# A change to a kernel

A Trainium2 kernel in Tile. Each change is traced through the code before it is run; then its result is given, and at the end why.

## The inputs

From the reference program:

~~~python
D_MODEL = 1024
BATCH = 1
SEQ = 256
DEPTH = 4
DEC_BATCH = 1
DEC_SEQ = 64
PAST_LEN = 256
CHUNK = 64
N_MIXERS = 3
N_RET = (DEPTH + 2) // 3
N_POOL = (DEPTH + 1) // 3
N_ATT = DEPTH // 3
D_FF = 2816
EPS = 1e-6
RET_HEADS = 4
RET_DK = D_MODEL // RET_HEADS
RET_DV = 2 * D_MODEL // RET_HEADS
ROPE_BASE = 10000.0
POOL_WINDOWS = (2, 4, 8, 16)
POOL_GROUPS = 4
POOL_GC = D_MODEL // POOL_GROUPS
POOL_BUF = 15
ATT_HEADS = 16
ATT_HD = D_MODEL // ATT_HEADS
LEFT_CHUNKS = 8
BAND_ROWS = LEFT_CHUNKS * CHUNK
REL_MIN = -(CHUNK - 1)
REL_MAX = 256
REL_SIZE = REL_MAX - REL_MIN + 1
NEG_INF = -1e30
kernel_name = 'hybrid_streaming_encoder_step'
F32 = jnp.float32
_drawn_inputs = setup_inputs
def setup_inputs(seed: int = 0) -> dict:
    key = jax.random.key(seed)
    ks = jax.random.split(key, 26)
    def nrm(k, shape, scale):
        return jax.random.normal(k, shape, F32) * scale
    wc = min(BAND_ROWS, PAST_LEN)
    d = D_MODEL
    return {
        'x_prompt': nrm(ks[0], (BATCH, SEQ, d), 1.0),
        'x_sample': nrm(ks[1], (DEC_BATCH, DEC_SEQ, d), 1.0),
        'c_prompt': nrm(ks[2], (BATCH, d), 1.0),
        'c_sample': nrm(ks[3], (DEC_BATCH, d), 1.0),
        'state_ret': nrm(ks[4], (N_RET, DEC_BATCH, RET_HEADS, RET_DK, RET_DV), 0.5),
        'state_pool': nrm(ks[5], (N_POOL, DEC_BATCH, POOL_BUF, d), 1.0),
        'cache_att_k': nrm(ks[6], (N_ATT, DEC_BATCH, wc, ATT_HEADS, ATT_HD), 1.0),
        'cache_att_v': nrm(ks[7], (N_ATT, DEC_BATCH, wc, ATT_HEADS, ATT_HD), 1.0),
        'norm_g': 1.0 + nrm(ks[8], (DEPTH, 3, d), 0.02),
        'ada_w': nrm(ks[9], (DEPTH, d, 9 * d), 0.5 * d ** -0.5),
        'ada_b': nrm(ks[10], (DEPTH, 9 * d), 0.02),
        'ffn1_w_in': nrm(ks[11], (DEPTH, d, 2 * D_FF), d ** -0.5),
        'ffn1_w_out': nrm(ks[12], (DEPTH, D_FF, d), D_FF ** -0.5),
        'ffn2_w_in': nrm(ks[13], (DEPTH, d, 2 * D_FF), d ** -0.5),
        'ffn2_w_out': nrm(ks[14], (DEPTH, D_FF, d), D_FF ** -0.5),
        'ret_w_in': nrm(ks[15], (N_RET, d, 6 * d), d ** -0.5),
        'ret_w_out': nrm(ks[16], (N_RET, 2 * d, d), (2 * d) ** -0.5),
        'ret_gn_g': 1.0 + nrm(ks[17], (N_RET, RET_HEADS, RET_DV), 0.02),
        'pool_w': nrm(ks[18], (N_POOL, POOL_GROUPS, POOL_GC, POOL_GC), POOL_GC ** -0.5),
        'pool_b': nrm(ks[19], (N_POOL, d), 0.02),
        'pool_scale': 1.0 + nrm(ks[20], (N_POOL, d), 0.02),
        'att_w_qkv': nrm(ks[21], (N_ATT, d, 3 * d), d ** -0.5),
        'att_w_o': nrm(ks[22], (N_ATT, d, d), d ** -0.5),
        'att_q_g': 1.0 + nrm(ks[23], (N_ATT, ATT_HD), 0.02),
        'att_k_g': 1.0 + nrm(ks[24], (N_ATT, ATT_HD), 0.02),
        'att_rel_bias': nrm(ks[25], (N_ATT, ATT_HEADS, REL_SIZE), 0.5),
    }
def setup_inputs(seed=0):
    import zlib
    import numpy as np
    out = dict(_drawn_inputs(seed))
    spreads = {}
    factors = {'cache_att_k': 2.8, 'ret_gn_g': 8.0, 'pool_b': 4.746, 'pool_scale': 8.0, 'att_q_g': 8.0}
    for name, (base, spread) in spreads.items():
        noise = np.random.default_rng([zlib.crc32(name.encode()), seed]).standard_normal(out[name].shape)
        drawn = base * np.exp(spread * noise) if base else spread * noise
        out[name] = __import__('jax').numpy.asarray(drawn.astype(out[name].dtype))
    for name, factor in factors.items():
        out[name] = (out[name] * factor).astype(out[name].dtype)
    return out
~~~

## The kernel

This version passes the check below. Parts that the changes do not touch are left out, as marked.

~~~python
import heapq
from collections import deque
from contextlib import ExitStack
import numpy as np
import concourse.bass as bass
import concourse.tile as tile
from concourse import mybir
from concourse._compat import with_exitstack
F32 = mybir.dt.float32
F32R = mybir.dt.float32r
I32 = mybir.dt.int32
AF = mybir.ActivationFunctionType
ALU = mybir.AluOpType
AX = mybir.AxisListType
PSUM = bass.MemoryType.PSUM
P = 128
D = 1024
KT = D // P
NP_, NS = 256, 64
NT = NP_ + NS
SEQS = ((0, NP_), (NP_, NT))
TOKT = ((0, 128), (128, 256), (256, 320))
NB = NT + 2
NPOOL = NB + 16
DEPTH = 4
DFF = 2816
FT = DFF // P
EPS = 1e-6
RH, RDK, RDV = 4, 256, 512
WINDOWS = (2, 4, 8, 16)
NBUF = 15
NPAIR = 8
HD = 64
REL_MIN, REL_MAX = -63, 256
NEG = -1e30
GAMMA = [1.0 - 2.0 ** (-5.0 - h) for h in range(RH)]
SUBS = []
for _i in range(DEPTH):
    SUBS += [("ffn1", _i), (("ret", "pool", "att")[_i % 3], _i), ("ffn2", _i)]
PE_STEP = 1
ROOM_IN = {"ffn": 0.3, "ret": 0.2, "poo": 0.0, "att": 0.0}
ROOM_OUT = {"ffn": 0.6, "ret": 0.5, "poo": 0.0, "att": 0.3}
AHEAD = 3
NRAW = 6
NTWIN, NWIDE = 24, 2
NSPLIT = AHEAD + 1
def sub_tiles(kind, layer):
# ... lines 48 to 58 left out
    elif kind == "ret":
        for h in range(RH):
            for base, n, w in ((0, 2, RDK), (D, 2, RDK), (2 * D, 4, RDV), (4 * D, 4, RDV)):
                for m in range(n):
                    for kt in range(KT):
                        out.append(("ret_w_in", j, kt, base + h * w + m * P))
        out += [("ret_w_out", j, kt, m * P) for m, kt in out_order(4 * RH, 12)]
    elif kind == "pool":
        for g in range(4):
            for kt in range(2):
                for m in range(2):
                    out.append(("pool_w", (j, g), kt, m * P))
    else:
        for hp, part in att_columns():
            for base in ((0, D), (2 * D,))[part]:
                for kt in range(KT):
                    out.append(("att_w_qkv", j, kt, base + hp * P))
        out += [("att_w_o", j, kt, m * P) for m, kt in out_order(NPAIR, 6)]
    return out
def out_order(nk, early):
    out = [(m, kt) for kts in (range(early), range(early, nk)) for m in range(4) for kt in kts]
    return out + [(m, kt) for m in range(4, KT) for kt in range(nk)]
def att_columns():
    late = (NPAIR - 3, NPAIR - 2, NPAIR - 1)
    out = [(0, 0), (1, 0), (0, 1), (1, 1)]
    for hp in range(2, NPAIR):
        out += [(hp, 0)] if hp in late else [(hp, 0), (hp, 1)]
    return out + [(hp, 1) for hp in late]
def chunk_starts(subs):
    starts, n = [], 0
    for kind, layer in subs:
        starts.append(n)
        n += len(sub_tiles(kind, layer)) // 8
    return starts, n
def ada_plan(subs):
    starts, total = chunk_starts(subs)
    due, room = {}, [0.0] * total
    for n, (kind, layer) in enumerate(subs):
# ... lines 97 to 117 left out
    at = 1.0
    for i, v in enumerate(on_pe):
        rest = min((due[u] - 2 - at) / (KT / PE_STEP * (k + 1)) for k, u in enumerate(on_pe[i:]))
        for kt in range(0, KT, PE_STEP):
            plan.setdefault(int(at), []).append(("a", v, kt))
            at += max(0.0, rest)
    return plan
def ada_layout(subs):
    return {v: what for todo in ada_plan(subs).values() for what, v, _ in todo} | {0: "a", 1: "a"}
class Consts:
    def __init__(self):
        self.at, self.parts, self.n = {}, [], 0
    def add(self, name, a):
        a = np.asarray(a, np.float32).reshape(P, -1)
        self.at[name] = (self.n, self.n + a.shape[1])
        self.parts.append(a)
        self.n += a.shape[1]
def constants():
    c = Consts()
    c.add("ident", np.eye(P))
    blk = np.zeros((P, 2))
    blk[:64, 0] = 1.0
    blk[64:, 1] = 1.0
    c.add("blk", blk)
    c.add("ones", np.ones((P, 1)))
    own = (np.arange(P) >= NP_ - NPOOL + P) & (np.arange(P) < NT - NPOOL + P)
    c.add("own", own)
    c.add("rest", ~own)
    return c
# ... lines 147 to 178 left out
CONSTS, TABLES = constants(), tables()
class Stream:
    def __init__(self, k, subs):
        self.k, self.nc = k, k.nc
        self.plan = ada_plan(subs)
# ... lines 184 to 196 left out
        self.chunk, self.pos = -1, 8
        for _ in range(NRAW):
            self.load()
    def load(self):
        if self.next_load >= len(self.units):
            return
        u = self.units[self.next_load]
        self.next_load += 1
        t = self.k.raw.tile([P, 1024], F32, tag="raw", name="raw")
        src = self.k.wmain[u[1]] if u[0] == "m" else self.k.wada[u[1], u[2]]
        self.nc.sync.dma_start(out=t, in_=src)
        self.loaded.append((u, t))
    def take(self, u):
        got, t = self.loaded.popleft()
        assert got == u, (got, u)
        return t
    def split_hi(self, c):
        if c < self.total:
            t = self.take(("m", c))
            hi = self.k.split.tile([P, 1024], F32R, tag="hi", name="hi")
            self.nc.scalar.activation(out=hi, in_=t, func=AF.Copy)
            self.split_t[c] = [hi, t]
    def split_lo(self, c):
        if c < self.total:
            hi, t = self.split_t[c]
            lo = self.k.split.tile([P, 1024], F32R, tag="lo", name="lo")
            self.nc.vector.tensor_tensor(out=lo, in0=t, in1=hi.bitcast(F32), op=ALU.subtract)
            self.load()
            self.split_t[c][1] = lo
    def next_tile(self):
        return self.next_tiles(1)
    def next_tiles(self, n):
        if self.pos == 8:
            self.split_t.pop(self.chunk, None)
            self.chunk += 1
            self.pos = 0
            self.split_hi(self.chunk + AHEAD)
            self.k.tick()
            for what, v, i in self.plan.get(self.chunk, []):
                if what == "a":
                    self.k.ada_pe(v, range(i, i + PE_STEP))
        elif self.pos == 4:
            self.k.tick()
            self.split_lo(self.chunk + AHEAD)
            for what, v, i in self.plan.get(self.chunk, []):
                if what == "d":
                    self.k.ada_dve(v, i)
        hi, lo = self.split_t[self.chunk]
        s = slice(self.pos * P, (self.pos + n) * P)
        self.pos += n
        return hi[:, s], lo[:, s]
class Kernel:
    def __init__(self, ctx, tc, a, subs):
        self.tc, self.nc, self.a = tc, tc.nc, a
        self.subs = subs
        self.wmain, self.wada = a["wmain"], a["wada"]
        self.now, self.queued, self.queue = 0, 0, []
        self.rx_at = 0
        self.unfinished = None
        one = self.one = ctx.enter_context(tc.tile_pool(name="one", bufs=1))
        self.raw = ctx.enter_context(tc.tile_pool(name="raw", bufs=NRAW))
        self.split = ctx.enter_context(tc.tile_pool(name="split", bufs=NSPLIT))
        self.mod = ctx.enter_context(tc.tile_pool(name="mod", bufs=4))
        self.small = ctx.enter_context(tc.tile_pool(name="small", bufs=2))
        self.twin = ctx.enter_context(tc.tile_pool(name="twin", bufs=NTWIN))
        self.wide = ctx.enter_context(tc.tile_pool(name="wide", bufs=NWIDE))
        self.mm = ctx.enter_context(tc.tile_pool(name="mm", bufs=2, space=PSUM))
        self.wk = ctx.enter_context(tc.tile_pool(name="wk", bufs=3, space=PSUM))
        self.adap = ctx.enter_context(tc.tile_pool(name="adap", bufs=1, space=PSUM))
        def load(name, shape):
            t = one.tile(shape, F32, tag=name, name=name)
            self.nc.sync.dma_start(out=t, in_=a[name])
            return t
        nc = self.nc
        self.ct = load("ct", [P, KT, 2])
        self.x = load("xt", [P, KT, NT])
        self.norm_g = load("norm_gt", [P, 3 * DEPTH, KT, 1])
        self.ada_b = load("ada_bt", [P, 9 * DEPTH, KT, 1])
        cst = load("cst", [P, CONSTS.n])
        self.ident, self.blk, self.ones = cst[:, 0:P], cst[:, P:P + 2], cst[:, P + 2:P + 3]
        self.own, self.rest = cst[:, P + 3:P + 4], cst[:, P + 4:P + 5]
        def load_late():
            tab = load("tab", [P, TABLES.n])
            self.vecs = load("vecs", [P, 52])
            def const(name, *dims):
                lo, hi = TABLES.at[name]
                ap = tab[:, lo:hi]
                return ap.rearrange("p (a b) -> p a b", b=dims[1]) if dims else ap
            self.cos, self.sin = const("cos"), const("sin")
            self.dec, self.kdec = const("dec", RH, 256), const("kdec", RH, 3)
            self.qdec = const("qdec", RH, NS)
        self.load_late = load_late
        self.cb = one.tile([P, 2, D], F32, tag="cb", name="cb")
        self.junk = one.tile([P, D], F32, tag="junk", name="junk")
        self.xh = one.tile([P, KT, NPOOL], F32R, tag="xh", name="xh")
        self.xl = one.tile([P, KT, NPOOL], F32R, tag="xl", name="xl")
        self.rx = one.tile([P, NPOOL], F32, tag="rx", name="rx")
        self.acc = one.tile([P, 384], F32, tag="acc", name="acc")
        self.cpad = one.tile([P, KT, 32], F32, tag="cpad", name="cpad")
# ... lines 296 to 300 left out
    def mm3(self, out, hi, lo, xh, xl, start, stop):
        t = self.nc.tensor
        t.matmul(out=out, lhsT=hi, rhs=xh, start=start, stop=False)
        t.matmul(out=out, lhsT=hi, rhs=xl, start=False, stop=False)
        t.matmul(out=out, lhsT=lo, rhs=xh, start=False, stop=stop)
    def banks(self):
        return self.mm.tile([P, 2, 512], F32, tag="mm", name="mm")
    def bank(self):
        return self.banks()[:, 0]
    def four_banks(self):
        t = (self.banks(), self.banks())
        return [t[i % 2][:, i // 2] for i in range(4)]
    def twins(self, name, dt=F32, n=2):
        return self.twin.tile([P, n, NB], dt, tag="twin", name=name)
    def single(self, name):
        return self.wide.tile([P, NT], F32, tag="wide", name=name)
    def parts(self, src):
        t = self.twins("part", F32R)
        hi, lo = t[:, 0, 0:NT], t[:, 1, 0:NT]
        self.nc.scalar.activation(out=hi, in_=src, func=AF.Copy)
        self.nc.vector.tensor_tensor(out=lo, in0=src, in1=hi.bitcast(F32), op=ALU.subtract)
        return hi, lo
    def parts_later(self, src, done):
        t = self.twins("part", F32R)
        hi, lo = t[:, 0, 0:NT], t[:, 1, 0:NT]
        self.nc.scalar.activation(out=hi, in_=src, func=AF.Copy)
        def rest():
            self.nc.vector.tensor_tensor(out=lo, in0=src, in1=hi.bitcast(F32), op=ALU.subtract)
            done((hi, lo))
        self.at(1, rest)
    def rsqrt(self, m, n):
        v = self.nc.vector
        y = self.small.tile([P, n], F32, tag=f"y{n}", name="y")
        hm = self.small.tile([P, n], F32, tag=f"hm{n}", name="hm")
        t = self.small.tile([P, n], F32, tag=f"nt{n}", name="nt")
# ... lines 336 to 342 left out
        return y
    def at(self, delay, f):
        self.queued += 1
        heapq.heappush(self.queue, (self.now + delay, self.queued, f))
    def after_norm(self, delay, f):
        self.at(max(delay, self.rx_at - self.now), f)
    def tick(self):
        self.now += 1
        while self.queue and self.queue[0][0] <= self.now:
            heapq.heappop(self.queue)[2]()
    def flush(self):
        while self.queue:
            heapq.heappop(self.queue)[2]()
    def ada_pe(self, v, kts):
        nc = self.nc
        for kt in kts:
            if kt == 0:
                self.ada_ps = self.adap.tile([P, 256], F32, tag="ada", name="ada")
            t = self.stream.take(("a", v, kt))
            for j in range(4):
                nc.tensor.matmul(out=self.ada_ps[32 * j:32 * j + 32, :], lhsT=self.cpad[:, kt, :],
                                 rhs=t[:, 256 * j:256 * j + 256], start=kt == 0, stop=kt == KT - 1)
            self.stream.load()
        if kts[-1] == KT - 1:
            tr = self.small.tile([P, KT, 32], F32, tag="adat", name="adat", bufs=1)
            nc.vector.transpose(out=tr.rearrange("p t s -> p (t s)"), in_=self.ada_ps)
            o = self.mod.tile([P, KT, 2], F32, tag=f"mod{v % 3}", name="mod")
            self.ada_end(v, o, tr[:, :, 0:2])
    def ada_dve(self, v, i):
        nc = self.nc
        if i == 0:
            self.modv[v] = self.mod.tile([P, KT, 2], F32, tag=f"mod{v % 3}", name="mod")
        t = self.stream.take(("d", v, i))
        for s in range(2):
            nc.vector.scalar_tensor_tensor(out=self.junk, in0=t, scalar=1.0, in1=self.cb[:, s], op0=ALU.mult,
                                           op1=ALU.mult, accum_out=self.modv[v][:, i, s:s + 1])
        self.stream.load()
        if i == KT - 1:
            self.ada_end(v, self.modv[v], self.modv[v])
    def ada_end(self, v, o, src):
        tt = self.nc.vector
        n, what = divmod(v, 3)
        dims = [P, KT, 2]
        tt.tensor_tensor(out=o, in0=src, in1=self.ada_b[:, v].to_broadcast(dims), op=ALU.add)
        kind = self.subs[n][0]
        if what == 1:
            tt.scalar_tensor_tensor(out=o, in0=o, scalar=1.0, in1=self.norm_g[:, n].to_broadcast(dims),
                                    op0=ALU.add, op1=ALU.mult)
        elif what == 2 and kind in ("ffn1", "ffn2"):
            tt.tensor_scalar(out=o, in0=o, scalar1=0.5, scalar2=None, op0=ALU.mult)
        self.modv[v] = o
    def operand_hi(self, n, t):
        g = self.modv[3 * n + 1]
        for s, (b, e) in enumerate(SEQS):
            self.nc.scalar.activation(out=self.xh[:, t, b:e], in_=self.x[:, t, b:e], func=AF.Copy,
                                      scale=g[:, t, s:s + 1])
    def operand_lo(self, n, t):
        g = self.modv[3 * n + 1]
        for s, (b, e) in enumerate(SEQS):
            self.nc.vector.scalar_tensor_tensor(
                out=self.xl[:, t, b:e], in0=self.x[:, t, b:e], scalar=g[:, t, s:s + 1],
                in1=self.xh[:, t, b:e].bitcast(F32), op0=ALU.mult, op1=ALU.subtract)
    def square(self, t):
        sq = self.acc if t == 0 else self.single("sq")
        self.nc.scalar.activation(out=sq[:, 0:NT], in_=self.x[:, t, :], func=AF.Square)
        return sq
    def add_square(self, t, sq):
        if t:
            self.nc.vector.tensor_tensor(out=self.acc[:, 0:NT], in0=self.acc[:, 0:NT], in1=sq[:, 0:NT], op=ALU.add)
    def shift_columns(self, n):
        nc = self.nc
        b = self.modv[3 * n]
        nc.scalar.activation(out=self.xh[:, :, NT:NB], in_=b, func=AF.Copy)
        nc.vector.tensor_tensor(out=self.xl[:, :, NT:NB], in0=b, in1=self.xh[:, :, NT:NB].bitcast(F32), op=ALU.subtract)
    def rstd(self, cols):
        ps = self.wk.tile([P, 512], F32, tag="wk", name="stat")
        for k, (b, e) in enumerate(cols):
            self.nc.tensor.matmul(out=ps[:, k:k + 1], lhsT=self.acc[:, b:e], rhs=self.ones, start=True, stop=True)
        m = self.small.tile([P, 3], F32, tag="m3", name="m3")
        self.nc.vector.tensor_scalar(out=m, in0=ps[:, 0:3], scalar1=1.0 / D, scalar2=EPS, op0=ALU.mult, op1=ALU.add)
        return self.rsqrt(m, 3)
    def begin(self):
        nc = self.nc
        st = {}
        def stat():
            st["y"] = self.rstd(tuple((P * k, P * k + P) for k in range(3)))
        def spread():
            y = st["y"]
            ps = self.wk.tile([P, 512], F32, tag="wk", name="rps")
            for k, (b, e) in enumerate(TOKT):
                nc.tensor.matmul(out=ps[:, b:e], lhsT=y[:, k:k + 1].to_broadcast([P, P]), rhs=self.ident[:, 0:e - b],
                                 start=True, stop=True)
            nc.vector.tensor_copy(out=self.rx[:, 0:NT], in_=ps[:, 0:NT])
        self.at(5, stat)
        self.at(8, spread)
        self.rx_at = self.now + 8
    def residual(self, n, m, ps, gain=None):
        nc = self.nc
        self.finish_operand()
        g = self.modv[3 * n + 2] if gain is None else gain
        for s, (b, e) in enumerate(SEQS):
            nc.vector.scalar_tensor_tensor(out=self.x[:, m, b:e], in0=ps[:, b:e], scalar=g[:, m, s:s + 1],
                                           in1=self.x[:, m, b:e], op0=ALU.mult, op1=ALU.add)
        self.after_residual(n, m)
# ... lines 447 to 452 left out
        def rest():
            self.operand_lo(n + 1, m)
            self.add_square(m, sq)
# ... lines 456 to 460 left out
    def finish_operand(self):
        f, self.unfinished = self.unfinished, None
        if f is not None:
            f()
    def project(self, ps, ncol=NB):
        for kt in range(KT):
            hi, lo = self.stream.next_tile()
            self.mm3(ps[:, 0:ncol], hi, lo, self.xh[:, kt, 0:ncol], self.xl[:, kt, 0:ncol], kt == 0, kt == KT - 1)
    def normed(self, ps):
        n = ps.shape[1]
        t = self.twins("twin", n=n)
        self.nc.vector.tensor_tensor(out=t, in0=ps[:, :, 0:NB],
                                     in1=self.rx[:, None, 0:NB].to_broadcast([P, n, NB]), op=ALU.mult)
        return [t[:, i] for i in range(n)]
    def shifted(self, t, func=AF.Identity):
        for s, (b, e) in enumerate(SEQS):
            self.nc.scalar.activation(out=t[:, b:e], in_=t[:, b:e], func=func, bias=t[:, NT + s:NT + s + 1])
        return t
    def ffn(self, n):
        nc = self.nc
        hid = []
        def evac(ps):
            g, u = self.normed(ps)
            self.shifted(g, AF.Silu)
            self.shifted(u)
            self.at(2, lambda: combine(g[:, 0:NT], u[:, 0:NT]))
        def combine(g, u):
            nc.vector.tensor_tensor(out=u, in0=u, in1=g, op=ALU.mult)
            self.parts_later(u, hid.append)
        self.begin()
        for m in range(FT):
            ps = self.banks()
            for kt in range(KT):
                for i in range(2):
                    hi, lo = self.stream.next_tile()
                    self.mm3(ps[:, i, 0:NB], hi, lo, self.xh[:, kt, 0:NB], self.xl[:, kt, 0:NB], kt == 0, kt == KT - 1)
            self.after_norm(1, lambda ps=ps: evac(ps))
        for m in range(KT):
            po = self.bank()
            for kt in range(FT):
                hi, lo = self.stream.next_tile()
                if m == 0 and kt == 0:
                    if n + 1 < len(self.subs):
                        self.shift_columns(n + 1)
                if kt >= len(hid):
                    self.flush()
                h, l = hid[kt]
                self.mm3(po[:, 0:NT], hi, lo, h, l, kt == 0, kt == FT - 1)
            self.residual(n, m, po)
    def retention(self, n, layer):
        nc, a, j = self.nc, self.a, layer // 3
        with self.tc.tile_pool(name=f"ret{n}", bufs=2) as rp:
            y1 = [None] * (4 * RH)
            self.begin()
            for h in range(RH):
                self.retention_head(rp, j, h, y1)
            self.out_projection(n, 4 * RH, 12, y1)
    def retention_head(self, rp, j, h, y1):
        nc, a = self.nc, self.a
        q, k, v, g, o, on = [], [], [], [], [], []
        vt = rp.tile([P, 3, RDV], F32, tag="vt", name="vt", bufs=1)
        kd = rp.tile([P, 3, RDK], F32, tag="kd", name="kd", bufs=1)
        sd = rp.tile([P, 448], F32, tag="sd", name="sd", bufs=1)
        qd = rp.tile([P, 2, NS], F32, tag="qd", name="qd", bufs=1)
        mv = self.small.tile([P, 3, 2], F32, tag="mv", name="mv")
        def wk():
            return self.wk.tile([P, 512], F32, tag="wk", name="wk")
        def linear(ps, dst):
            dst += [self.shifted(t) for t in self.normed(ps)]
        def gated(ps):
            g.extend(self.shifted(t, AF.Silu) for t in self.normed(ps))
        def rotate(z):
            z0, z1 = (t[:, 0:NT] for t in z)
            r = self.twins("rot")
            r0, r1 = r[:, 0, 0:NT], r[:, 1, 0:NT]
            v_ = nc.vector.tensor_tensor
            v_(out=r0, in0=z0, in1=self.cos, op=ALU.mult)
            v_(out=r1, in0=z1, in1=self.sin, op=ALU.mult)
            v_(out=r0, in0=r0, in1=r1, op=ALU.subtract)
            v_(out=z0, in0=z0, in1=self.sin, op=ALU.mult)
            v_(out=z1, in0=z1, in1=self.cos, op=ALU.mult)
            v_(out=r1, in0=z0, in1=z1, op=ALU.add)
            z[:] = [r0, r1]
        def halves(t):
            return ((0, P, 0),) if t < 2 else ((0, NS, 0), (0, NS, NS))
        def k_rows(ts):
            ps = wk()
            for i, t in enumerate(ts):
                b, e = TOKT[t]
                for d in range(2):
                    nc.tensor.transpose(out=ps[0:e - b, 256 * i + P * d:256 * i + P * d + P], in_=k[d][:, b:e],
                                        identity=self.ident)
            for i, t in enumerate(ts):
                for b, e, o in halves(t):
                    nc.scalar.activation(out=kd[o:o + e, t, :], in_=ps[b:e, 256 * i:256 * i + 256], func=AF.Copy,
                                         scale=self.kdec[b:e, h, t:t + 1])
        def v_rows(t):
            b, e = TOKT[t]
            ps = wk()
            for i in range(4):
                nc.tensor.transpose(out=ps[0:e - b, P * i:P * i + P], in_=v[i][:, b:e], identity=self.ident)
            for b, e, o in halves(t):
                nc.scalar.activation(out=vt[o:o + e, t, :], in_=ps[b:e, :], func=AF.Copy)
        def scores():
            ps = wk()
            for out, kb, ke, qb, qe in ((ps[:, 0:256], 0, 128, 0, 256), (ps[:, 256:384], 128, 256, 128, 256),
                                        (ps[0:NS, 384:448], 256, 320, 256, 320)):
                for d in range(2):
                    nc.tensor.matmul(out=out, lhsT=k[d][:, kb:ke], rhs=q[d][:, qb:qe], start=d == 0, stop=d == 1)
            nc.vector.tensor_tensor(out=sd[:, 0:256], in0=ps[:, 0:256], in1=self.dec[:, h, :], op=ALU.mult)
            nc.vector.tensor_tensor(out=sd[:, 256:384], in0=ps[:, 256:384], in1=self.dec[:, h, 0:128], op=ALU.mult)
            nc.vector.tensor_tensor(out=sd[0:NS, 384:448], in0=ps[0:NS, 384:448], in1=self.dec[0:NS, h, 0:NS],
                                    op=ALU.mult)
            for d in range(2):
                nc.vector.tensor_tensor(out=qd[:, d], in0=q[d][:, NP_:NT], in1=self.qdec[:, h, :], op=ALU.mult)
        def attend(t):
            if t == 0:
                nc.vector.memset(mv, 1.0)
            r = TOKT[t][1] - TOKT[t][0]
            ps = wk()
            pairs = (((sd[:, 0:128], vt[:, 0]),), ((sd[:, 128:256], vt[:, 0]), (sd[:, 256:384], vt[:, 1])),
                     ((qd[:, 0], s0[:, 0]), (qd[:, 1], s0[:, 1]), (sd[0:NS, 384:448], vt[0:NS, 2])))[t]
            for i, (w, x) in enumerate(pairs):
                nc.tensor.matmul(out=ps[0:r, :], lhsT=w, rhs=x, start=i == 0, stop=i == len(pairs) - 1)
            o.append(ps)
            st = self.small.tile([P, 6], F32, tag="bn", name="bn")
            nc.vector.bn_stats(out=st[0:r], in_=ps[0:r, :])
            nc.vector.bn_aggr(out=mv[0:r, t, :], in_=st[0:r])
        def group_norm():
            m = self.small.tile([P, 3], F32, tag="gnm", name="gnm")
            nc.vector.tensor_scalar(out=m, in0=mv[:, :, 1], scalar1=EPS, scalar2=None, op0=ALU.add)
            y = self.rsqrt(m, 3)
            nb = self.small.tile([P, 3], F32, tag="gnb", name="gnb")
            nc.vector.scalar_tensor_tensor(out=nb, in0=mv[:, :, 0], scalar=-1.0, in1=y, op0=ALU.mult, op1=ALU.mult)
            for t, (b, e) in enumerate(TOKT):
                r = e - b
                u = rp.tile([P, RDV], F32, tag="on", name="on", bufs=3)
                nc.scalar.activation(out=u[0:r], in_=o[t][0:r, :], func=AF.Identity, scale=y[0:r, t:t + 1],
                                     bias=nb[0:r, t:t + 1])
                on.append(u)
        def gate(i):
            ps = wk()
            for t, (b, e) in enumerate(TOKT):
                nc.tensor.transpose(out=ps[:, b:e], in_=on[t][0:e - b, P * i:P * i + P],
                                    identity=self.ident[0:e - b, 0:e - b])
            c = 16 * j + 4 * h + i
            y = self.single("y")
            nc.vector.scalar_tensor_tensor(out=y, in0=ps[:, 0:NT], scalar=self.vecs[:, c:c + 1], in1=g[i][:, 0:NT],
                                           op0=ALU.mult, op1=ALU.mult)
            y1[4 * h + i] = self.parts(y)
        def state_prompt(d):
            ps = wk()
            for t in range(2):
                nc.tensor.matmul(out=ps, lhsT=kd[:, t, P * d:P * d + P], rhs=vt[:, t], start=t == 0, stop=t == 1)
            st = rp.tile([P, RDV], F32, tag="st", name="st", bufs=3)
            nc.scalar.activation(out=st, in_=ps, func=AF.Copy)
            nc.gpsimd.dma_start(out=a["ret_p"][j, h, d], in_=st)
        def state_sample():
            ps = [wk(), wk()]
            for d in range(2):
                r = slice(NS * d, NS * d + NS)
                nc.tensor.matmul(out=ps[d], lhsT=kd[r, 2, P * d:P * d + P], rhs=vt[r, 2], start=True, stop=True)
            for d in range(2):
                st = rp.tile([P, RDV], F32, tag="st", name="st", bufs=3)
                nc.vector.scalar_tensor_tensor(out=st, in0=s0[:, d], scalar=float(GAMMA[h] ** 64), in1=ps[d],
                                               op0=ALU.mult, op1=ALU.add)
                nc.gpsimd.dma_start(out=a["ret_s"][j, h, d], in_=st)
        def columns(f):
            ps = self.banks()
            for i in range(2):
                self.project(ps[:, i])
            self.after_norm(1, lambda: f(ps))
        s0 = None
        def load_state():
            nonlocal s0
            s0 = rp.tile([P, 2, RDV], F32, tag="s0", name="s0", bufs=1)
            nc.gpsimd.dma_start(out=s0, in_=a["s0"][j, h])
        self.at(12, load_state)
        for z in (q, k):
            columns(lambda ps, z=z: linear(ps, z))
            self.after_norm(1, lambda z=z: rotate(z))
        self.at(7, lambda: k_rows((0, 1)))
        self.at(8, scores)
        self.at(9, lambda: k_rows((2,)))
        for _ in range(2):
            columns(lambda ps: linear(ps, v))
        for t in range(3):
            self.at(4 + t, lambda t=t: v_rows(t))
            self.at(7 + t, lambda t=t: attend(t))
        self.at(9, group_norm)
        last = h == RH - 1
        for i in range(4):
            self.at(13 + (1 if last else 2) * i, lambda i=i: gate(i))
        for d in range(2):
            self.at(18 + d if last else 14 + 2 * d, lambda d=d: state_prompt(d))
        self.at(20, state_sample)
        for _ in range(2):
            columns(gated)
    def out_projection(self, n, nk, early, operands):
        ps = dict(enumerate(self.four_banks()))
        for i, (m, kt) in enumerate(out_order(nk, early)):
            hi, lo = self.stream.next_tile()
            if i == 0 and n + 1 < len(self.subs):
                self.shift_columns(n + 1)
            if operands[kt] is None:
                self.flush()
            if kt == 0 and m >= 4:
                ps[m] = self.bank()
            h, l = operands[kt]
            self.mm3(ps[m][:, 0:NT], hi, lo, h, l, kt == 0, kt == nk - 1)
            if kt == nk - 1:
                self.residual(n, m, ps[m])
    def pooling(self, n, layer):
# ... lines 674 to 676 left out
        with self.tc.tile_pool(name=f"pool{n}", bufs=1) as pp:
            def one(name, shape):
                return pp.tile(shape, F32, tag=name, name=name)
# ... lines 680 to 697 left out
            for q in range(2):
                if q == 1:
                    ps |= {(t, 1): self.wk.tile([P, 512], F32, tag="wk", name="pm") for t in (1, 2)}
# ... lines 701 to 707 left out
                if q == 0:
# ... lines 709 to 711 left out
                    for m in range(KT):
                        for s, (c0, c1) in enumerate(SEQS):
                            nc.gpsimd.tensor_scalar(out=self.x[:, m, c0:c1], in0=self.x[:, m, c0:c1],
                                                    scalar1=add[:, m, s:s + 1], scalar2=None, op0=ALU.add)
            if n + 1 < len(self.subs):
                self.shift_columns(n + 1)
            for t in range(3):
                nc.scalar.activation(out=u[t][:, 0:512], in_=ps[t, 0], func=AF.Copy, scale=y[:, t:t + 1])
            for t in range(3):
                v.tensor_scalar(out=u[t][:, 512:D], in0=ps[t, 1], scalar1=y[:, t:t + 1], scalar2=None, op0=ALU.mult)
            for m in range(KT):
                po = self.bank()
                for t, (w0, w1, b0, b1) in enumerate(((0, 256, 0, 256), (256, 384, 128, 256), (384, 448, 256, 320))):
                    nc.tensor.matmul(out=po[:, b0:b1], lhsT=u[t][:, P * m:P * m + P], rhs=win[:, m // 2, w0:w1],
                                     start=t != 1, stop=t != 0)
                self.residual(n, m, po, gain)
            rp = self.wk.tile([P, 512], F32, tag="wk", name="rps")
            for t, (c0, c1) in enumerate(TOKT):
# ... lines 730 to 733 left out
            for s, (_, e) in enumerate(SEQS):
# ... lines 735 to 737 left out
                v.tensor_tensor(out=r, in0=r, in1=b[:, :, s:s + 1].to_broadcast(full), op=ALU.add)
            nc.gpsimd.dma_start(out=a["pool_o"], in_=rows)
    def attention(self, n, layer):
        nc, a = self.nc, self.a
        with self.tc.tile_pool(name=f"att{n}", bufs=2) as ap:
            o1 = [None] * NPAIR
            self.begin()
            pairs = [self.attention_pair(ap, hp, o1) for hp in range(NPAIR)]
            for hp, part in att_columns():
                pairs[hp][part]()
            self.out_projection(n, NPAIR, 6, o1)
    def attention_pair(self, ap, hp, o1):
        nc, a = self.nc, self.a
        ts = nc.vector.tensor_scalar
        fb, fs, ck, cv, vt, pr, pt = (None,) * 7
        z = {}
        def start():
            nonlocal fb, fs, ck, cv, vt, pr, pt
            fb = ap.tile([P, 2, 384], F32, tag="fb", name="fb")
            nc.gpsimd.dma_start(out=fb, in_=a["fb"][:, hp])
            nc.gpsimd.memset(fb[0:64, :, 320:384], NEG)
            fs = ap.tile([P, NT], F32, tag="fs", name="fs")
            nc.gpsimd.dma_start(out=fs, in_=a["fs"][:, hp])
            ck = ap.tile([P, NP_], F32, tag="ck", name="ck")
            nc.gpsimd.dma_start(out=ck, in_=a["ckt"][:, hp])
            vt = ap.tile([P, 3, P], F32, tag="vt", name="vt")
            pr = ap.tile([P, 1088], F32, tag="pr", name="pr")
            pt = [ap.tile([P, 384], F32, tag=f"pt{e}", name="pt", bufs=1) for e in range(3)]
        def old_values():
            nonlocal cv
            cv = ap.tile([P, 2, P], F32, tag="cv", name="cv")
            nc.gpsimd.dma_start(out=cv, in_=a["cv"][:, :, P * hp:P * hp + P])
        def wk():
            return self.wk.tile([P, 512], F32, tag="wk", name="wk")
        def linear(ps, names):
            sq = self.twins("sq") if names == "qk" else None
            for i, (t, name) in enumerate(zip(self.normed(ps), names)):
                z[name] = self.shifted(t)[:, 0:NT]
                if name == "v":
                    nc.gpsimd.dma_start(out=a["v_o"][hp], in_=z[name])
                else:
                    z[name + "2"] = sq[:, i]
                    nc.scalar.activation(out=z[name + "2"][:, 0:NT], in_=z[name], func=AF.Square)
        def stats():
# ... lines 782 to 788 left out
            m = self.small.tile([P, 12], F32, tag="m12", name="m12")
            ts(out=m, in0=ps[:, 0:12], scalar1=1.0 / HD, scalar2=EPS, op0=ALU.mult, op1=ALU.add)
            y = z["y"] = self.rsqrt(m, 12)
            rq = z["rq"] = self.small.tile([P, 6], F32, tag="rq", name="rq")
            ts(out=rq, in0=y[:, 0:6], scalar1=HD ** -0.5, scalar2=None, op0=ALU.mult)
        def v_rows():
            ps = wk()
            for t, (b, e) in enumerate(TOKT):
                nc.tensor.transpose(out=ps[0:e - b, P * t:P * t + P], in_=z["v"][:, b:e], identity=self.ident)
            nc.scalar.activation(out=vt[:, 0:2].rearrange("p a b -> p (a b)"), in_=ps[:, 0:256], func=AF.Copy)
            nc.scalar.activation(out=vt[0:NS, 2], in_=ps[0:NS, 256:384], func=AF.Copy)
        def keys():
            ps = wk()
            for t, (b, e) in enumerate(TOKT):
                r = e - b
                w = z["y"][0:r, 6 + 2 * t:8 + 2 * t]
                for i in range(2):
                    nc.tensor.matmul(out=ps[64 * i:64 * i + 64, b:e], lhsT=w[:, i:i + 1].to_broadcast([r, 64]),
                                     rhs=self.ident[0:r, 0:r], start=True, stop=True)
            t = self.twins("keys")
            kn, kq = t[:, 0, 0:NT], t[:, 1, 0:NT]
            nc.vector.scalar_tensor_tensor(out=kn, in0=z["k"], scalar=self.vecs[:, 49:50], in1=ps[:, 0:NT],
                                           op0=ALU.mult, op1=ALU.mult)
            ts(out=kq, in0=kn, scalar1=self.vecs[:, 48:49], scalar2=None, op0=ALU.mult)
            nc.gpsimd.dma_start(out=a["k_o"][hp], in_=kn)
            z["kq"] = kq
            ts(out=ck, in0=ck, scalar1=self.vecs[:, 48:49], scalar2=None, op0=ALU.mult)
        def softmax(parts):
            n = len(parts)
            nm = self.small.tile([P, n], F32, tag=f"nm{n}", name="nm")
            sm = self.small.tile([P, n], F32, tag=f"sm{n}", name="sm")
            for i, p in enumerate(parts):
                nc.vector.tensor_reduce(out=nm[:, i:i + 1], in_=p, axis=AX.X, op=ALU.max, negate=True)
                nc.scalar.activation(out=p, in_=p, func=AF.Exp, bias=nm[:, i:i + 1], accum_out=sm[:, i:i + 1])
            nc.vector.reciprocal(out=sm, in_=sm)
            for i, p in enumerate(parts):
                ts(out=p, in0=p, scalar1=sm[:, i:i + 1], scalar2=None, op0=ALU.mult)
        def scored(out, ps, rq, bias):
            nc.vector.scalar_tensor_tensor(out=out, in0=ps, scalar=rq, in1=bias, op0=ALU.mult, op1=ALU.add)
        def prompt_scores():
            q, k = z["q"], z["kq"]
            parts = []
# ... lines 831 to 839 left out
            softmax(parts)
        def sample_scores():
            ps = wk()
            q, k = z["q"], z["kq"]
# ... lines 844 to 851 left out
            softmax([p])
        def turn(e):
            ps = wk()
            src = [pr[:, c:min(c + P, 1088)] for c in range(384 * e, min(384 * e + 384, 1088), P)]
            for i, p in enumerate(src):
                r = p.shape[1]
                nc.tensor.transpose(out=ps[0:r, P * i:P * i + P], in_=p, identity=self.ident)
            if e < 2:
                nc.scalar.activation(out=pt[e], in_=ps[:, 0:384], func=AF.Copy)
            else:
                nc.scalar.activation(out=pt[e][:, 0:256], in_=ps[:, 0:256], func=AF.Copy)
                nc.scalar.activation(out=pt[e][0:NS, 256:384], in_=ps[0:NS, 256:384], func=AF.Copy)
        def values():
            ps = wk()
            for e in range(2):
                r = slice(64 * e, 64 * e + 64)
                s = pt[2].rearrange("p (t x) -> p t x", t=3)[:, :, 64 * e:64 * e + 64]
                for out, pairs in ((ps[r, 0:128], ((vt[:, 0, r], pt[e][:, 0:128]),)),
                                   (ps[r, 128:256], ((vt[:, 0, r], pt[e][:, 128:256]), (vt[:, 1, r], pt[e][:, 256:384]))),
                                   (ps[r, 256:320], ((cv[:, 0, r], s[:, 0]), (cv[:, 1, r], s[:, 1]),
                                                     (vt[0:NS, 2, r], s[0:NS, 2])))):
                    for i, (w, x) in enumerate(pairs):
                        nc.tensor.matmul(out=out, lhsT=w, rhs=x, start=i == 0, stop=i == len(pairs) - 1)
            o1[hp] = self.parts(ps[:, 0:NT])
        def columns(names):
            ps = self.banks()[:, 0:len(names)]
            for i in range(len(names)):
                self.project(ps[:, i])
            self.after_norm(1, lambda: linear(ps, names))
        def first():
            start()
            columns("qk")
            for delay, f in ((4, stats), (7, keys), (9, prompt_scores), (10, sample_scores), (6, old_values), (13, lambda: turn(0)),
                             (14, lambda: turn(1)), (15, lambda: turn(2)), (17, values)):
                self.at(delay, f)
        def second():
            columns("v")
            self.at(5, v_rows)
        return first, second
def build(ctx, tc, a, subs=SUBS):
    k = Kernel(ctx, tc, a, subs)
    nc = k.nc
    k.stream = Stream(k, subs)
    nc.scalar.activation(out=k.cpad[:, :, 0:2], in_=k.ct, func=AF.Silu)
    for t in range(KT):
        k.add_square(t, k.square(t))
    k.ada_pe(1, range(KT))
    for t in range(KT):
        k.operand_hi(0, t)
        k.operand_lo(0, t)
    k.ada_pe(0, range(0, 6))
    k.stream.split_hi(0)
    k.stream.split_lo(0)
    k.ada_pe(0, range(6, 8))
    k.shift_columns(0)
    for c in range(1, AHEAD):
        k.stream.split_hi(c)
        k.stream.split_lo(c)
    k.load_late()
    nc.gpsimd.dma_start(out=k.cb, in_=a["cb"])
    nc.scalar.activation(out=k.cb, in_=k.cb, func=AF.Silu)
    for n, (kind, layer) in enumerate(subs):
        if kind in ("ffn1", "ffn2"):
            k.ffn(n)
        elif kind == "ret":
            k.retention(n, layer)
        elif kind == "pool":
            k.pooling(n, layer)
        else:
            k.attention(n, layer)
@with_exitstack
def kernel_body(ctx, tc, a, subs=SUBS):
    with tc.manual_schedule():
        build(ctx, tc, a, subs)
def feature_major(v, n):
    return np.ascontiguousarray(np.asarray(v).reshape(n, KT, P).transpose(2, 0, 1))
def lay_out(inputs, subs=SUBS):
    i = {k: np.asarray(v) for k, v in inputs.items()}
    f = np.float32
    tiles = [t for kind, layer in subs for t in sub_tiles(kind, layer)]
    wmain = np.empty((len(tiles) // 8, P, 8, P), f)
    for n, (w, j, kt, col) in enumerate(tiles):
# ... lines 934 to 951 left out
    vecs = np.concatenate([
# ... lines 953 to 955 left out
        np.tile(qg, 2)[:, None], np.tile(kg, 2)[:, None], np.tile(qg, 2)[:, None], np.tile(kg, 2)[:, None],
# ... lines 957 to 975 left out
OUTS = {
# ... lines 977 to 983 left out
def kernel(**inputs):
# ... lines 985 to 988 left out
    for name, v in lay_out(inputs).items():
        v = np.ascontiguousarray(v, dtype=np.float32)
        arrays[f"in_{name}"] = v
        a[name] = nc.dram_tensor(f"in_{name}", v.shape, F32, kind="ExternalInput").ap()
    for name, shape in OUTS.items():
        a[name] = nc.dram_tensor(f"out_{name}", shape, F32, kind="ExternalOutput").ap()
# ... lines 995 to 1008 left out
~~~

## The check

Each version is built for the chip and then run in the instruction-level simulator with its race detector on. The run must end, and the outputs must be finite and agree with the reference within bounds. A version can fail by a data race, a semaphore race, a deadlock, NaN or inf, wrong values, a read of memory that it has not written, or a refusal by the build. The simulator fills memory that was never written with NaN and refuses most reads of bytes that still belong to an earlier tile. Tile gives a tile its slot at its first write; tiles of one tag take their slots in the order in which the code first writes them, while other ready work may be reordered; a deadlock over slots is found when the kernel is built.

## Change 1, to the kernel above

~~~diff
--- before.py
+++ after.py
@@ -38,9 +38,18 @@
 for _i in range(DEPTH):
     SUBS += [("ffn1", _i), (("ret", "pool", "att")[_i % 3], _i), ("ffn2", _i)]
 PE_STEP = 1
-ROOM_IN = {"ffn": 0.3, "ret": 0.2, "poo": 0.0, "att": 0.0}
+ROOM_IN = {"ffn": 0.4, "ret": 0.2, "poo": 0.0, "att": 0.0}
 ROOM_OUT = {"ffn": 0.6, "ret": 0.5, "poo": 0.0, "att": 0.3}
 AHEAD = 3
+STAT_AT = 5
+SPREAD_AT = 8
+RET_DELAYS = (7, 8, 8, 4, 5, 8, 13, 2, 18, 14, 2, 20)
+ATT_EARLY = (6,)
+RET_EARLY = (9,)
+ATT_DELAYS = (3,6,8,10,12,13,14,15)
+ATT_GAP = 3
+ATT_LATE = 4
+V_DELAY = 5
 NRAW = 6
 NTWIN, NWIDE = 24, 2
 NSPLIT = AHEAD + 1
@@ -62,7 +71,7 @@
                 for m in range(n):
                     for kt in range(KT):
                         out.append(("ret_w_in", j, kt, base + h * w + m * P))
-        out += [("ret_w_out", j, kt, m * P) for m, kt in out_order(4 * RH, 12)]
+        out += [("ret_w_out", j, kt, m * P) for m, kt in out_order(4 * RH, RET_EARLY)]
     elif kind == "pool":
         for g in range(4):
             for kt in range(2):
@@ -73,17 +82,17 @@
             for base in ((0, D), (2 * D,))[part]:
                 for kt in range(KT):
                     out.append(("att_w_qkv", j, kt, base + hp * P))
-        out += [("att_w_o", j, kt, m * P) for m, kt in out_order(NPAIR, 6)]
+        out += [("att_w_o", j, kt, m * P) for m, kt in out_order(NPAIR, ATT_EARLY)]
     return out
 def out_order(nk, early):
-    out = [(m, kt) for kts in (range(early), range(early, nk)) for m in range(4) for kt in kts]
+    cuts = (0, *early, nk)
+    out = [(m, kt) for a, b in zip(cuts, cuts[1:]) for m in range(4) for kt in range(a, b)]
     return out + [(m, kt) for m in range(4, KT) for kt in range(nk)]
 def att_columns():
-    late = (NPAIR - 3, NPAIR - 2, NPAIR - 1)
     out = [(0, 0), (1, 0), (0, 1), (1, 1)]
     for hp in range(2, NPAIR):
-        out += [(hp, 0)] if hp in late else [(hp, 0), (hp, 1)]
-    return out + [(hp, 1) for hp in late]
+        out += [(hp, 0)] if hp >= ATT_LATE else [(hp, 0), (hp, 1)]
+    return out + [(hp, 1) for hp in range(ATT_LATE, NPAIR)]
 def chunk_starts(subs):
     starts, n = [], 0
     for kind, layer in subs:
@@ -236,8 +245,8 @@
                 if what == "a":
                     self.k.ada_pe(v, range(i, i + PE_STEP))
         elif self.pos == 4:
+            self.split_lo(self.chunk + AHEAD)
             self.k.tick()
-            self.split_lo(self.chunk + AHEAD)
             for what, v, i in self.plan.get(self.chunk, []):
                 if what == "d":
                     self.k.ada_dve(v, i)
@@ -269,6 +278,7 @@
             return t
         nc = self.nc
         self.ct = load("ct", [P, KT, 2])
+        self.stream = Stream(self, subs)
         self.x = load("xt", [P, KT, NT])
         self.norm_g = load("norm_gt", [P, 3 * DEPTH, KT, 1])
         self.ada_b = load("ada_bt", [P, 9 * DEPTH, KT, 1])
@@ -276,6 +286,8 @@
         self.ident, self.blk, self.ones = cst[:, 0:P], cst[:, P:P + 2], cst[:, P + 2:P + 3]
         self.own, self.rest = cst[:, P + 3:P + 4], cst[:, P + 4:P + 5]
         def load_late():
+            self.cb = load("cb", [P, 2, D])
+            self.at(6, lambda: nc.scalar.activation(out=self.cb, in_=self.cb, func=AF.Silu))
             tab = load("tab", [P, TABLES.n])
             self.vecs = load("vecs", [P, 52])
             def const(name, *dims):
@@ -286,7 +298,6 @@
             self.dec, self.kdec = const("dec", RH, 256), const("kdec", RH, 3)
             self.qdec = const("qdec", RH, NS)
         self.load_late = load_late
-        self.cb = one.tile([P, 2, D], F32, tag="cb", name="cb")
         self.junk = one.tile([P, D], F32, tag="junk", name="junk")
         self.xh = one.tile([P, KT, NPOOL], F32R, tag="xh", name="xh")
         self.xl = one.tile([P, KT, NPOOL], F32R, tag="xl", name="xl")
@@ -433,9 +444,9 @@
                 nc.tensor.matmul(out=ps[:, b:e], lhsT=y[:, k:k + 1].to_broadcast([P, P]), rhs=self.ident[:, 0:e - b],
                                  start=True, stop=True)
             nc.vector.tensor_copy(out=self.rx[:, 0:NT], in_=ps[:, 0:NT])
-        self.at(5, stat)
-        self.at(8, spread)
-        self.rx_at = self.now + 8
+        self.at(STAT_AT, stat)
+        self.at(SPREAD_AT, spread)
+        self.rx_at = self.now + SPREAD_AT
     def residual(self, n, m, ps, gain=None):
         nc = self.nc
         self.finish_operand()
@@ -514,7 +525,7 @@
             self.begin()
             for h in range(RH):
                 self.retention_head(rp, j, h, y1)
-            self.out_projection(n, 4 * RH, 12, y1)
+            self.out_projection(n, 4 * RH, RET_EARLY, y1)
     def retention_head(self, rp, j, h, y1):
         nc, a = self.nc, self.a
         q, k, v, g, o, on = [], [], [], [], [], []
@@ -634,26 +645,26 @@
         def load_state():
             nonlocal s0
             s0 = rp.tile([P, 2, RDV], F32, tag="s0", name="s0", bufs=1)
-            nc.gpsimd.dma_start(out=s0, in_=a["s0"][j, h])
+            (nc.gpsimd if h else nc.sync).dma_start(out=s0, in_=a["s0"][j, h])
         self.at(12, load_state)
         for z in (q, k):
             columns(lambda ps, z=z: linear(ps, z))
             self.after_norm(1, lambda z=z: rotate(z))
-        self.at(7, lambda: k_rows((0, 1)))
-        self.at(8, scores)
-        self.at(9, lambda: k_rows((2,)))
+        self.at(RET_DELAYS[0], lambda: k_rows((0, 1)))
+        self.at(RET_DELAYS[1], scores)
+        self.at(RET_DELAYS[2], lambda: k_rows((2,)))
         for _ in range(2):
             columns(lambda ps: linear(ps, v))
         for t in range(3):
-            self.at(4 + t, lambda t=t: v_rows(t))
-            self.at(7 + t, lambda t=t: attend(t))
-        self.at(9, group_norm)
+            self.at(RET_DELAYS[3] + t, lambda t=t: v_rows(t))
+            self.at(RET_DELAYS[4] + t, lambda t=t: attend(t))
+        self.at(RET_DELAYS[5], group_norm)
         last = h == RH - 1
         for i in range(4):
-            self.at(13 + (1 if last else 2) * i, lambda i=i: gate(i))
+            self.at(RET_DELAYS[6] + (1 if last else RET_DELAYS[7]) * i, lambda i=i: gate(i))
         for d in range(2):
-            self.at(18 + d if last else 14 + 2 * d, lambda d=d: state_prompt(d))
-        self.at(20, state_sample)
+            self.at(RET_DELAYS[8] + d if last else RET_DELAYS[9] + RET_DELAYS[10] * d, lambda d=d: state_prompt(d))
+        self.at(RET_DELAYS[11], state_sample)
         for _ in range(2):
             columns(gated)
     def out_projection(self, n, nk, early, operands):
@@ -720,7 +731,7 @@
             for t in range(3):
                 v.tensor_scalar(out=u[t][:, 512:D], in0=ps[t, 1], scalar1=y[:, t:t + 1], scalar2=None, op0=ALU.mult)
             for m in range(KT):
-                po = self.bank()
+                po = self.wk.tile([P, 512], F32, tag="wk", name="pw") if m % 2 else self.bank()
                 for t, (w0, w1, b0, b1) in enumerate(((0, 256, 0, 256), (256, 384, 128, 256), (384, 448, 256, 320))):
                     nc.tensor.matmul(out=po[:, b0:b1], lhsT=u[t][:, P * m:P * m + P], rhs=win[:, m // 2, w0:w1],
                                      start=t != 1, stop=t != 0)
@@ -741,11 +752,12 @@
         nc, a = self.nc, self.a
         with self.tc.tile_pool(name=f"att{n}", bufs=2) as ap:
             o1 = [None] * NPAIR
+            self.chain = 0
             self.begin()
             pairs = [self.attention_pair(ap, hp, o1) for hp in range(NPAIR)]
             for hp, part in att_columns():
                 pairs[hp][part]()
-            self.out_projection(n, NPAIR, 6, o1)
+            self.out_projection(n, NPAIR, ATT_EARLY, o1)
     def attention_pair(self, ap, hp, o1):
         nc, a = self.nc, self.a
         ts = nc.vector.tensor_scalar
@@ -797,6 +809,7 @@
                 nc.tensor.transpose(out=ps[0:e - b, P * t:P * t + P], in_=z["v"][:, b:e], identity=self.ident)
             nc.scalar.activation(out=vt[:, 0:2].rearrange("p a b -> p (a b)"), in_=ps[:, 0:256], func=AF.Copy)
             nc.scalar.activation(out=vt[0:NS, 2], in_=ps[0:NS, 256:384], func=AF.Copy)
+            meet()
         def keys():
             ps = wk()
             for t, (b, e) in enumerate(TOKT):
@@ -873,6 +886,10 @@
                     for i, (w, x) in enumerate(pairs):
                         nc.tensor.matmul(out=out, lhsT=w, rhs=x, start=i == 0, stop=i == len(pairs) - 1)
             o1[hp] = self.parts(ps[:, 0:NT])
+        def meet():
+            z["met"] = z.get("met", 0) + 1
+            if z["met"] == 2:
+                self.at(1, values)
         def columns(names):
             ps = self.banks()[:, 0:len(names)]
             for i in range(len(names)):
@@ -881,17 +898,18 @@
         def first():
             start()
             columns("qk")
-            for delay, f in ((4, stats), (7, keys), (9, prompt_scores), (10, sample_scores), (6, old_values), (13, lambda: turn(0)),
-                             (14, lambda: turn(1)), (15, lambda: turn(2)), (17, values)):
-                self.at(delay, f)
+            self.chain = max(self.now, self.rx_at - 1, self.chain + ATT_GAP)
+            steps = (stats, keys, prompt_scores, sample_scores, lambda: turn(0), lambda: turn(1), lambda: turn(2), meet)
+            self.at(self.chain - self.now + 6, old_values)
+            for delay, f in zip(ATT_DELAYS, steps):
+                self.at(self.chain - self.now + delay, f)
         def second():
             columns("v")
-            self.at(5, v_rows)
+            self.at(V_DELAY, v_rows)
         return first, second
 def build(ctx, tc, a, subs=SUBS):
     k = Kernel(ctx, tc, a, subs)
     nc = k.nc
-    k.stream = Stream(k, subs)
     nc.scalar.activation(out=k.cpad[:, :, 0:2], in_=k.ct, func=AF.Silu)
     for t in range(KT):
         k.add_square(t, k.square(t))
@@ -908,8 +926,6 @@
         k.stream.split_hi(c)
         k.stream.split_lo(c)
     k.load_late()
-    nc.gpsimd.dma_start(out=k.cb, in_=a["cb"])
-    nc.scalar.activation(out=k.cb, in_=k.cb, func=AF.Silu)
     for n, (kind, layer) in enumerate(subs):
         if kind in ("ffn1", "ffn2"):
             k.ffn(n)
~~~

### Trace

1. The diff in order.
   - `ROOM_IN["ffn"]` goes from 0.3 to 0.4 (pace of the ada units). New constants appear.
   - `out_order` takes a tuple of cuts, on the host and in the kernel: retention 9, attention 6.
   - `att_columns`: the late pairs are 4 to 7 instead of 5 to 7.
   - `split_lo` moves before `tick` at pos 4 (tags `lo`, `raw`).
   - `Stream` is built inside `__init__`, after `ct`.
   - `cb` becomes a load on the sync queue in `load_late`, and its Silu is queued with `at(6)`.
   - `begin`: the same numbers under names. Retention: new delays, and `s0` of head 0 comes through sync.
   - Pooling: odd `m` takes a `wk` bank.
   - Attention: `chain`, `ATT_DELAYS`, `meet`, and `values` queued by the second `meet`. Tags `pt0..2`, `vt`, `pr`, `wk` are touched in new order.

2. `out_order(16, (9,))`. The cuts are (0, 9, 16). For m = 0..3 kt runs 0..8, then 9..15, then m = 4..7 run whole. `sub_tiles` and `out_projection` call it with the same constant, so the weights match. The four groups lie in four different banks of `four_banks`, so one group's `start` cannot clear another's written-bits, which the Trainium skill's PSUM page says happens per bank and quadrant. `operands[kt] is None` still flushes. This closes.

3. Stream moved. `load` uses `k.raw`, `k.wmain`, `k.wada` and `k.nc`, all set above the new line. Part of `Stream.__init__` is left out. Swapping `split_lo` and `tick` at pos 4 changes no take order, as no printed queued function calls `take`.

4. `cb`. Is it read by `ada_dve` before the Silu? `now` is 1 and 2 in chunk 0, 3 and 4 in chunk 1, and 6 at pos 4 of chunk 2, where `tick` precedes the "d" work. A "d" unit in chunk 0 or 1 would use the raw values. The lines of `ada_plan` that place the "d" units are left out, so this stays open and carries no weight.

5. Retention. Relative to the end of the v columns: `v_rows(t)` at 4, 5, 6, `attend(t)` at 5, 6, 7, `group_norm` at 8. Each `attend` follows its `v_rows`. The three `o` banks are held from 7 to 8. At 7 only `attend(2)` takes `wk`, its slot coming from an evacuated `v_rows(2)`. `k_rows` fall at -1 and 0, `scores` at 0. The previous head (period 24 ticks) ends with `state_sample` at -4, before `kd` is rewritten. `s0` on sync waits only for earlier work. No fault appears here.

6. Pooling. Each `po` is read by `residual` right after its matmuls, so alternate `wk` and `mm` slots turn over. Each operand stays within one bank. This is fine.

7. Attention tick counts. A "qk" part is 16 tiles, 2 chunks, 4 ticks; a "v" part is 2 ticks. Put `now` = 0 at `begin`, `rx_at` = 8. After (0,0) `now` = 4 and `chain` = max(4, 7, 3) = 7. After (1,0) `now` = 8, chain 10. (0,1) gives 10, (1,1) gives 12. (2,0): 16, chain 16. (2,1): 18. (3,0): 22, chain 22. (3,1): 24. (4,0): 28, chain 28. (5,0): 32, chain 32. (6,0): 36. (7,0): 40. (4,1): 42.

8. Who holds `pt`? `pt = [ap.tile([P, 384], F32, tag=f"pt{e}", name="pt", bufs=1) ...]` gives one slot per e. Pair p+1's `turn(e)` writes the slot first in `nc.scalar.activation(out=pt[e], ...)`, and it can only get it once `values` of pair p has read its `pt[e]`. In the old code turn 0 came at +13, values at +17, and the next pair at least 4 ticks later, so the tie at 17 fell to `values`, queued earlier. That order kept the single slot sound.

9. New order, pairs 0 and 1. Pair 0: turns at 19, 20, 21, `meet` at 22, `v_rows` at 10 + 5 = 15 (the first `meet`). The second `meet` queues `values` for 23. Pair 1: turns at 10 + 12 = 22, 23, 24. So `turn(0)` of pair 1 is emitted at tick 22, before `values` of pair 0 at 23. Is that already fatal? `turn(0)` and `turn(1)` of pair 1 take two `wk` banks whose copies wait; `values` of pair 0 needs a third bank and tiles already written. Taken alone, with each engine only keeping its own order, the PE could still reach `values`. So by this pair the order is wrong.

10. Pairs 4 and 5. Pair 4: chain 28, turns at 40, 41, 42, its `meet` at 43. Its "v" columns end at 42, `linear` runs at 43, and `v_rows` at 42 + 5 = 47. Hence `values` of pair 4 is queued only at tick 47 for 48. Pair 5: chain 32, turns at 44, 45, 46. Its `turn(0)` copy at 44 needs `pt0`, which pair 4 holds until `values` at 48.

11. Can the wait resolve here? `values` of pair 4 reads `vt[:, 0, r]`, written by `v_rows` of pair 4 with `nc.scalar.activation(out=vt[:, 0:2]...)` at tick 47. That copy stands behind the `turn(0)` copy of tick 44 on ScalarE, whose queue the Trainium skill's PSUM page calls strict FIFO. The cycle is: copy of turn 0, pair 5 → `values`, pair 4 → `vt` copy, pair 4 → copy of turn 0, pair 5.

12. Would reordering of ready ScalarE work break it? `v_rows` also does `ps = wk()`. Tag `wk` has `bufs=3`, and its first writes go in code order. Turns 0, 1, 2 of pair 5 (44, 45, 46) each hold one bank until their copy into `pt0`, `pt1`, `pt2` runs, and all three copies wait for `values` of pair 4. All three slots are therefore held before the bank of `v_rows` at 47, so its transposes never start. The cycle survives without the FIFO argument.

13. Does a flush or another caller rescue pair 4? `flush` runs only from `out_projection` when an operand is None, after all columns. `meet` needs both calls, and nothing else queues `values`. `old_values` at 34 is not involved. The left-out lines of `attention_pair` (`stats`, the scores) change neither `bufs=1` nor the delays.

14. Weighing. The slot cycle on `pt` between pairs 4 and 5 holds on every schedule and is found when the kernel is built, before any value is computed. The early Silu question of step 4 could only matter in a run that happens, so it ranks below. The expected outcome is a deadlock over slots in the attention layer.

Verdict before the run: it deadlocks (chance of passing: 4 in 100).

### Result

The version deadlocked.

~~~text
DeadlockException: Deadlock detected!
Tile cv_16701 (needed by I-16702, InstDMACopy from kernel.py::781) is waiting for a slot of tag 'cv' (without tag= or offset=, a tile's tag is its name) of pool 'att7' (bufs=2); all of that tag's slots are held by cv_16335, cv_16464.
Tile pt_16119 (needed by I-16700, InstActivation from kernel.py::873) is waiting for a slot of tag 'pt0' of pool 'att7' (bufs=1); all of that tag's slots are held by pt_16046.
Tile wk_16741 (needed by I-16742, InstMatmult from kernel.py::887) is waiting for a slot of tag 'wk' (without tag= or offset=, a tile's tag is its name) of pool 'wk' (bufs=3); all of that tag's slots are held by wk_16696, wk_16730, wk_16735.
Tile raw_16780 (needed by I-16781, InstDMACopy from kernel.py::216) is waiting for a slot of tag 'raw' (without tag= or offset=, a tile's tag is its name) of pool 'raw' (bufs=6); all of that tag's slots are held by raw_16395, raw_16446, raw_16462, raw_16535, raw_16640, raw_16694.
If the tiles on a line above must be live at the same time, raise bufs= for their tag or give some of them another tag.
  line 1011, in kernel: with tile.TileContext(nc) as tc:
~~~

## Trying a fix

In pool att7, the copy at line 873 waits for pt0: `turn(0)` of pair 1 at tick 22. Pair 0 holds pt0 until `values`, whose matmul at line 887 waits for wk_16741. The 3 wk slots belong to both started turns of pair 1 (22, 23) and `v_rows` of pair 2 (18 + 5 = 23); the last is the holder step 9 missed. Pair 0's `meet` at 22 runs before `turn(0)`, but `self.at(1, values)` pushes `values` to 23, behind all three. The cv and raw waits only follow. A repair must emit each `values` before the next pair's `turn(0)`. Calling it inside `meet` does so without more SBUF. The same slip stands at pairs 4 and 5 (step 10), where `ATT_LATE = 4` puts `v_rows` at 47, after `turn(0)` at 44.

~~~diff
--- before.py
+++ after.py
@@ -49,5 +49,5 @@
 ATT_DELAYS = (3,6,8,10,12,13,14,15)
 ATT_GAP = 3
-ATT_LATE = 4
+ATT_LATE = 5
 V_DELAY = 5
 NRAW = 6
@@ -890,5 +890,5 @@
             z["met"] = z.get("met", 0) + 1
             if z["met"] == 2:
-                self.at(1, values)
+                values()
         def columns(names):
             ps = self.banks()[:, 0:len(names)]
~~~

Chains become 7, 10, 16, 22, 28, 34, 38, 42. `values` falls at 22, 25, 31, 37, 43, 49, 53, 57; the next `turn(0)` at 22, 28, 34, 40, 46, 50, 54. The tie at 22 goes to the earlier queued `meet`. `v_rows` of pairs 2 to 7, at 23, 29, 35, 49, 51, 53, also follows the `values` that frees its vt slot. Space is unchanged. The risks are the early `cb` reads and effects resting on lines left out. Chance of passing: 85 in 100.

The patched version passed the check.

The run confirms that direct `values()` with `ATT_LATE = 5` builds and passes; it was not run on a chip, and neither edit was tested alone. The patch cures the fault, giving up the tick between `meet` and `values` and the fourth late pair. "A repair must emit each `values`" first is too strong: separate `pt` storage per pair would also break the cycle of pairs 0 to 2. The tie at 22 leaves no slack.

## Why change 1 failed

The task text decides it: a slot is given at first write, and one tag's first writes go in code order, so a bank asked for behind the stalled copies comes too late. In the first kernel `values` at +17 tied with the next pair's `turn(0)` (4 + 13) and was queued earlier. The direct call restores that order, with `ATT_LATE = 5` for pairs 4 and 5.

On a chip. The build stops while the instructions are being ordered, so no program exists and nothing reaches a chip.

The trace in hindsight. The forecast of a deadlock was right. Step 8 decided it: the single `pt` slot and the lost order of `values` before `turn(0)`. The pair was wrong.

Step 9 is false in "`values` of pair 0 needs a third bank": `v_rows` of pair 2, also at tick 23 and queued earlier, holds one, so it needs a fourth. Its "the PE could still reach `values`" fails with it.

Step 14 places the cycle "between pairs 4 and 5"; the `cv` tile asked for right after the stalled copy fits tick 22, pairs 0 to 2. The cycle of steps 10 to 12 was never reached; by their count the direct call alone leaves it, so `ATT_LATE` was changed too, but no run tested that alone. Step 12 also omits `prompt_scores` of pair 6 at 44, whose lines are left out. Step 13 is too wide in "`flush` runs only from `out_projection`": `ffn` calls it too, though not inside an attention layer.

Step 4 rested on left-out `ada_plan`. The deadlock left it open; the patched version keeps that Silu and passes, so within the check's bounds it does no harm.

To carry over. When delays of queued steps change, list every step of all pairs, in queueing order, from the tick of the next writer of a held slot to the tick of the step that frees it, with the slots each takes. Check that the step freeing a `bufs=1` tag still gets its own bank after the next writer of that tag has stalled.
